# A change to a kernel

A Trainium2 kernel in raw Bass. Each change is traced through the code before it is run; then its result is given, and at the end why.

## The inputs

From the reference program:

~~~python
D_MODEL = 1024
BATCH = 1
SEQ = 256
DEPTH = 1
CHUNK = 64
Q_BLOCK = 128
RWKV_WIDTH = D_MODEL // 2
RWKV_HEAD = 64
RWKV_HEADS = RWKV_WIDTH // RWKV_HEAD
DECAY_LORA = 64
AAA_LORA = 64
GATE_LORA = 128
DIFF_WIDTH = D_MODEL - RWKV_WIDTH
DIFF_HEAD = 64
DIFF_HEADS = DIFF_WIDTH // (2 * DIFF_HEAD)
MEM_LEN = 256
XATTN_HEADS = 4
XATTN_HEAD = D_MODEL // XATTN_HEADS
N_EXPERTS = 32
TOP_K = 4
D_FF = D_MODEL
SWIGLU_LIMIT = 7.0
SWIGLU_ALPHA = 1.702
MOE_BLOCK = 256
NORM_EPS = 1e-5
GN_EPS = 64e-5
RWKV_COL_SIZES = (RWKV_WIDTH, RWKV_WIDTH, RWKV_WIDTH, DECAY_LORA, AAA_LORA, GATE_LORA)
SHIFT_COLS = sum(RWKV_COL_SIZES)
IN_COLS = SHIFT_COLS + 3 * DIFF_WIDTH
kernel_name = "hybrid_rwkv7_diffattn_moe_block"
_drawn_inputs = setup_inputs
def setup_inputs(seed: int = 0) -> dict:
    key = jax.random.key(seed)
    ks = iter(jax.random.split(key, 40))
    L, D, E, F = DEPTH, D_MODEL, N_EXPERTS, D_FF
    nrm = lambda shape, s: jax.random.normal(next(ks), shape, jnp.float32) * s
    ratio = jnp.linspace(0.0, 1.0, RWKV_WIDTH, dtype=jnp.float32)
    return {
        "x": nrm((BATCH, SEQ, D), 1.0),
        "mem": nrm((BATCH, MEM_LEN, D), 1.0),
        "norm1_g": 1.0 + nrm((L, D), 0.02),
        "w_in": nrm((L, D, IN_COLS), D ** -0.5),
        "mu_shift": jax.random.uniform(next(ks), (L, SHIFT_COLS), jnp.float32),
        "w0": (-6.5 + 5.0 * ratio ** 0.9)[None, :] + nrm((L, RWKV_WIDTH), 0.1),
        "w2": nrm((L, DECAY_LORA, RWKV_WIDTH), 0.1 * DECAY_LORA ** -0.5),
        "a0": nrm((L, RWKV_WIDTH), 0.1),
        "a2": nrm((L, AAA_LORA, RWKV_WIDTH), AAA_LORA ** -0.5),
        "g2": nrm((L, GATE_LORA, RWKV_WIDTH), GATE_LORA ** -0.5),
        "k_k": 0.85 + nrm((L, RWKV_WIDTH), 0.02),
        "k_a": 1.0 + nrm((L, RWKV_WIDTH), 0.02),
        "r_k": nrm((L, RWKV_HEADS, RWKV_HEAD), 0.1),
        "lnx_g": 1.0 + nrm((L, RWKV_WIDTH), 0.02),
        "lnx_b": nrm((L, RWKV_WIDTH), 0.02),
        "lam_q1": nrm((L, DIFF_HEAD), 0.1),
        "lam_k1": nrm((L, DIFF_HEAD), 0.1),
        "lam_q2": nrm((L, DIFF_HEAD), 0.1),
        "lam_k2": nrm((L, DIFF_HEAD), 0.1),
        "subln_g": 1.0 + nrm((L, 2 * DIFF_HEAD), 0.02),
        "w_out": nrm((L, D, D), D ** -0.5),
        "norm2_g": 1.0 + nrm((L, D), 0.02),
        "mem_norm_g": 1.0 + nrm((L, D), 0.02),
        "wq_x": nrm((L, D, D), D ** -0.5),
        "wkv_x": nrm((L, D, 2 * D), D ** -0.5),
        "wo_x": nrm((L, D, D), D ** -0.5),
        "norm3_g": 1.0 + nrm((L, D), 0.02),
        "router_w": nrm((L, D, E), D ** -0.5),
        "router_b": nrm((L, E), 0.01),
        "moe_w1": nrm((L, E, D, 2 * F), D ** -0.5),
        "moe_b1": nrm((L, E, 2 * F), 0.01),
        "moe_w2": nrm((L, E, F, D), F ** -0.5),
        "moe_b2": nrm((L, E, D), 0.01),
        "final_g": 1.0 + nrm((D,), 0.02),
    }
def setup_inputs(seed=0):
    import zlib
    import numpy as np
    out = dict(_drawn_inputs(seed))
    spreads = {}
    factors = {'w2': 4.234,
     'k_k': 4.781,
     'k_a': 2.906,
     'lnx_g': 2.67,
     'norm2_g': 5.141,
     'mem_norm_g': 4.244,
     'moe_b1': 38.543,
     'moe_b2': 44.625,
     'final_g': 8.089,
     'norm3_g': 3.971,
     'router_b': 8.0}
    for name, (base, spread) in spreads.items():
        noise = np.random.default_rng([zlib.crc32(name.encode()), seed]).standard_normal(out[name].shape)
        drawn = base * np.exp(spread * noise) if base else spread * noise
        out[name] = __import__('jax').numpy.asarray(drawn.astype(out[name].dtype))
    for name, factor in factors.items():
        out[name] = (out[name] * factor).astype(out[name].dtype)
    return out
~~~

## The kernel

This version passes the check below. Parts that the changes do not touch are left out, as marked.

~~~python
import itertools
from contextlib import ExitStack
import concourse.bass as bass
from concourse import mybir
F32 = mybir.dt.float32
I32 = mybir.dt.int32
U32 = mybir.dt.uint32
ALU = mybir.AluOpType
ACT = mybir.ActivationFunctionType
AX = mybir.AxisListType
P = 128
T = 256
NT = T // P
D = 1024
KC = D // P
# ... lines 16 to 18 left out
HD = 64
SHIFT = 3 * RW + 64 + 64 + 128
DH = 4
XH = 4
E = 32
# ... lines 24 to 28 left out
EPS = 1e-5
GN_EPS = 64e-5
LAMBDA_INIT = 0.8 - 0.6
XSCALE = (D // XH) ** -0.5
# ... lines 33 to 38 left out
SLOTS = 5
# ... lines 40 to 44 left out
BLK = 64
PASSES = T // BLK
ROWS = [("norm1_g", KC), ("mu_shift", SHIFT // P), ("w0", 4), ("a0", 4), ("k_k", 4), ("k_a", 4), ("r_k", 4),
        ("lnx_g", 4), ("lnx_b", 4), ("norm2_g", KC), ("mem_norm_g", KC), ("norm3_g", KC), ("subln_g", 1)]
ROW = {}
NROWS = 0
for _name, _n in ROWS:
    ROW[_name] = NROWS
    NROWS += _n
# ... lines 54 to 59 left out
ORDER = list(PRE_CHUNKS)
def program(nc, a, out):
    with ExitStack() as ctx:
# ... lines 63 to 65 left out
        def sem(name):
            if name not in sems:
                sems[name] = ctx.enter_context(nc.semaphore(name))
            return sems[name]
# ... lines 70 to 72 left out
        ps = ctx.enter_context(nc.psum_tensor("ps", [P, 8, 512], F32))
        def cut(at, *shape):
            n = 1
            for s in shape:
                n *= s
            assert at + n <= NF
            v = arena[:, at:at + n]
            if len(shape) == 2:
                v = v.rearrange("p (a b) -> p a b", a=shape[0])
            if len(shape) == 3:
                v = v.rearrange("p (a b c) -> p a b c", a=shape[0], b=shape[1])
            if len(shape) == 4:
                v = v.rearrange("p (a b c d) -> p a b c d", a=shape[0], b=shape[1], c=shape[2])
            return v
# ... lines 87 to 99 left out
        H0, XT0, E0, P0, AR0, BT0, KT0, BK0, GT0, QD0 = 0, 2048, 4096, 11264, 14848, 16896, 17920, 18944, 20992, 22016
        h = cut(H0, NT, D)
        xT = cut(XT0, KC, T)
        lw, cs, aa, kk, t1, t2 = (cut(E0 + 1024 * n, NP, T) for n in range(6))
        t3 = cut(QD0 + 2048, NP, T)
        pT = cut(P0, SHIFT // P, T)
        rT, kT, vT = (pT[:, 4 * n:4 * n + 4, :] for n in range(3))
# ... lines 107 to 113 stand in the diff
        Zr = cut(E0, NT, NH, 2 * HD)
        Vn, Bn, Kn = (cut(E0 + 2048 + 1024 * n, NT, RW) for n in range(3))
        Zf = cut(E0 + 5120, NT, NH, 2 * HD)
        LGMH = side(4, NT, NH, 4 * P)
        XTb = side(8, NT, NH, P)
        Z1 = side(9, NT, NH, P)
        Lsb = side(9, NT, NH, P)
        Z2 = cut(BK0, NT, NH, P)
        PhiPsi = side(8, NCH, NP, 2 * HD)
        kmT = side(10, KC, T)
        memT = side(3, KC, T)
        memN = side(4, NT, D)
        vm = side(11, NT, D)
        soft = [cut(XT0 + 1024, 2, 512)] * 2 + [side(11, 2, 2, 512)[:, 1]]
        St = cut(BK0, NCH, NP, HD)
# ... lines 129 to 135 stand in the diff
        atT = [cut(P0 + 2048 + 512 * n, 512) for n in range(2)]
        L16, X16, w16 = (cut(E0 + 5120 + 256 * n, SUB, SUB) for n in range(3))
        rk = cut(E0 + 6144, NP, T)
        krs, kra, krb = (cut(KT0 + 256 * n, T) for n in range(3))
# ... lines 140 to 146 stand in the diff
        x2T = cut(E0 + 2048, KC, T)
        oT = cut(E0 + 2048, KC, T)
        px = [cut(P0 + 1024 * n, 2, 2, T) for n in range(XH // 2)]
        pxT = [cut(AR0 + 1024 * n, NT, 2, T) for n in range(XH // 2)]
        x3T = cut(E0, KC, T)
# ... lines 152 to 157 left out
        M0 = P0
# ... lines 159 to 167 left out
        fing = cut(M0 + 4480, D)
        flat = lambda v: v.rearrange("p a b -> p (a b)")
        units = [flat(ring[:, 4 * u:4 * u + 4, :]) for u in range(3)] + [cut(XT0, UNIT), cut(BT0, UNIT)]
        ident = sb("ident", [P, P])
# ... lines 172 to 177 left out
        ones = sb("ones", [P, P])
# ... lines 179 to 181 left out
        prm = sb("prm", [P, NROWS])
        rws = sb("rws", [P, KC, E])
        rbs = sb("rbs", [P, E])
# ... lines 185 to 188 left out
        st = sb("st", [P, 64])
# ... lines 190 to 197 left out
        drained = [sem(f"bank{b}_drained") for b in range(8)]
        where, count = {}, [0] * 8
        def place(name, bank):
            assert name not in where
            count[bank] += 1
# ... lines 203 to 215 stand in the diff
        chunk("in1")
        for n in range(2):
            place(f"lw{n}", 2 + n)
            place(f"la{n}", 4 + n)
            place(f"lg{n}", 6 + n)
# ... lines 221 to 247 left out
        for nm in ("z2", "z3"):
            for g in range(4):
                place(f"{nm}{g}", 2 + g)
# ... lines 251 to 288 left out
        for n in range(XH // 2):
            for i in range(NT):
                place(f"xs{n}{i}", 2 + 2 * n + i)
# ... lines 292 to 306 left out
        def begin(pe, name):
            b, k = where[name]
            if k > 1:
                pe.wait_ge(drained[b], k - 1)
            return ps[:, b, :]
        def done(ins, name):
            ins.then_inc(filled[where[name][0]], 1)
        def product(eng, name):
            b, k = where[name]
            eng.wait_ge(filled[b], k)
            return ps[:, b, :]
        def drain(ins, name):
            ins.then_inc(drained[where[name][0]], 1)
        def taken(eng, name):
            b, k = where[name]
            eng.wait_ge(drained[b], k)
        landed = [sem(f"slot{s}_landed") for s in range(PRE)]
        unit_landed = [sem(f"unit{u}_landed") for u in range(SLOTS)]
        uses = [len(range(u, UNITS_ALL, SLOTS)) for u in range(SLOTS)]
        eused = sem("expert_units_used")
# ... lines 327 to 343 stand in the diff
                e, t = n // PER, n % PER
                src, dst = (w1v[e, t] if t < 2 else w2v[e]), units[n % SLOTS]
                return (dst, src) if half is None else (dst[:, half * H:(half + 1) * H], src[:, half * H:(half + 1) * H])
            def load(n, half=None):
                sp.dma_start(*unit(n, half)).then_inc(unit_landed[n % SLOTS], 16)
            def released(n, half=1):
                e, t = n // PER, n % PER
                if t == 0:
                    sp.wait_ge(eused, 3 * e + half + 1)
                elif half == 0:
                    sp.wait_ge(eused, 3 * e + t + 1)
                else:
                    sp.wait_ge(sem("hid_filled" if t == 1 else "yy_filled"), e + 1)
            early = [1, 4]
            for n, (w, part) in enumerate(PRE_CHUNKS.values()):
                if n >= PRE:
                    product(sp, ORDER[n - PRE])
                sp.dma_start(ring[:, n % PRE, :], a[w][part]).then_inc(landed[n % PRE], 16)
# ... lines 362 to 374 stand in the diff
                        sp.wait_ge(sem("yT_ready"), NT)
                    load(early.pop(0))
            assert not early
            sp.wait_ge(sem("yy_ready"), 1)
            for c in range(2):
                sp.dma_start(yy[c * BLK:c * BLK + E, :], a["moe_b2"][0][:, c * 512:(c + 1) * 512]).then_inc(sem("b2_in"), 16)
            sp.wait_ge(sem("cross_through"), 1)
            load(2)
            product(sp, "kv7")
            product(sp, "wo2")
            product(sp, "wo3")
            load(0)
            for g in range(4):
                sp.dma_start(b1a[g * E:(g + 1) * E, :], a["moe_b1"][0][:, g * 512:(g + 1) * 512]).then_inc(sem("b1_in"), 16)
            sp.dma_start(fing[:, :], a["final_g"].unsqueeze(0).to_broadcast([P, D])).then_inc(sem("fing_in"), 16)
            product(sp, "logit1")
            load(3)
            for n in range(SLOTS, UNITS_ALL - 1):
                if n in SPLIT:
# ... lines 394 to 396 left out
                    sp.dma_start(*unit(n, 1)).then_inc(sem(f"unit{n}_rest_landed"), 16)
# ... lines 398 to 402 left out
            sp.dma_start(*unit(UNITS_ALL - 1, 1)).then_inc(sem("last_rest_landed"), 16)
            sp.wait_ge(sem("npass_ready"), 1)
            np_ = sp.value_load(npass[0:1, 0:1], min_val=1, max_val=PASSES)
            with sp.If(np_ > 1):
                with sp.Fori(1, np_) as q:
                    sp.wait_ge(sem("yy_filled"), q * E)
                    for n in range(UNITS_ALL):
                        if n >= SLOTS:
                            e, t = (n - SLOTS) // PER, (n - SLOTS) % PER
                            if t == 0:
                                sp.wait_ge(eused, q * (3 * E) + (3 * e + 2))
                            else:
                                sp.wait_ge(sem("hid_filled" if t == 1 else "yy_filled"), q * E + (e + 1))
# ... lines 416 to 418 left out
                    sp.dma_start(*unit(UNITS_ALL - 1, 1)).then_inc(sem("last_rest_landed"), 16)
            for i in range(NT):
                for c in range(2):
                    sp.wait_ge(sem("y_ready"), 2 * i + c + 1)
                    sp.dma_start(out[0, i * P:(i + 1) * P, c * 512:(c + 1) * 512], h[:, i, c * 512:(c + 1) * 512])\
                      .then_inc(sem("out_written"), 16)
            sp.wait_ge(sem("out_written"), 64)
        @block.gpsimd
        def _(pool):
            g = nc.gpsimd
            n = [0]
            def link(ins):
                n[0] += 1
                ins.then_inc(sem("pool_step"), 1)
                pool.wait_ge(sem("pool_step"), n[0])
            link(g.memset(ident[:, :], 0.0))
            link(g.affine_select(out=ident[:, :], in_=ident[:, :], compare_op=ALU.not_equal, fill=1.0, base=0,
                                 pattern=[[-1, P]], channel_multiplier=1))
            pool.sem_inc(sem("ident_ready"), 1)
            g.memset(ones[:, :], 1.0).then_inc(sem("ones_ready"), 1)
# ... lines 439 to 481 left out
            product(pool, "ksum")
# ... lines 483 to 485 left out
        @block.scalar
        def _(act):
            s = nc.scalar
            n = [0]
            def link(ins):
# ... lines 491 to 507 stand in the diff
                src = product(act, name)
                drain(s.activation(dst, view(src) if view else src, ACT.Copy), name)
            two = lambda v: v.rearrange("p (a b) -> p a b", a=2)
            def unshifted(m):
                src = two(product(act, f"in{m}"))
                for q in range(2):
                    j = 2 * m + q
                    s.activation(pT[:, j, :], src[:, q, :], ACT.Identity, scale=mu1[:, j:j + 1]).then_inc(sem("unshifted_ready"), 1)
# ... lines 516 to 523 left out
            for m in range(2):
                for (z, dst, b0) in (("lw", lw, 0), ("la", aa, 4)):
                    src = two(product(act, f"{z}{m}"))
                    for q in range(2):
                        j = 2 * m + q
                        ins = s.activation(dst[:, j, :], src[:, q, :], ACT.Tanh, bias=w0h[:, b0 + j:b0 + j + 1], scale=0.5)
                        if q == 0:
                            link(ins)
                    drain(ins, f"{z}{m}")
# ... lines 533 to 549 left out
            for i in range(NT):
                for q in range(2):
                    copy(Lsb[:, i, q:NH:2, :], f"L{i}{q}", lambda v: v.rearrange("p (h k) -> p h k", h=NP))
                    taken(act, f"L{i}{q}")
# ... lines 554 to 575 left out
            four = lambda v: v.rearrange("p (h k) -> p h k", h=4)
            for q in range(4):
                copy(Z1[:, q // 2, 4 * (q % 2):4 * (q % 2) + 4, :], f"z1{q}", four)
            def exps(u):
# ... lines 580 to 582 left out
                if u == 1:
                    product(act, "at0")
                for c in range(2):
                    src = ps[:, where[f"sc{u}{c}"][0], :]
                    for m, hh in enumerate(heads):
# ... lines 588 to 592 left out
                    drain(ins, f"sc{u}{c}")
                    taken(act, f"sc{u}{c}")
                act.sem_inc(sem("dexp_ready"), 1)
            def head_outputs(u):
# ... lines 597 to 600 left out
                for hh in heads:
                    link(s.activation(osq[:, :], odn[:, i, hh * P:(hh + 1) * P], ACT.Square,
                                      accum_out=st[:, 8 + 4 * i + hh:9 + 4 * i + hh]))
# ... lines 604 to 625 left out
            for i in range(NT):
                for hh in range(DH):
                    link(s.activation(odn[:, i, hh * P:(hh + 1) * P], odn[:, i, hh * P:(hh + 1) * P], ACT.Copy,
                                      scale=st[:, 8 + 4 * i + hh:9 + 4 * i + hh]))
# ... lines 630 to 633 left out
            for i in range(NT):
                o = product(act, f"odT{i}")
                drain(s.activation(xT[:, NP:KC, i * P:(i + 1) * P], four(o), ACT.Copy, scale=lam[:, 5:6]), f"odT{i}")
            act.wait_ge(sem("centred_ready"), 1)
            for hh in range(NH):
                link(s.activation(osq[:, 0:HD], Yn[:, 0, hh * HD:(hh + 1) * HD], ACT.Square, accum_out=st[:, 16 + hh:17 + hh]))
# ... lines 640 to 643 left out
            o = four(product(act, "ynT1"))
            for j in range(NP):
                r = ROW["lnx_g"] + j
                ins = s.activation(xT[:, j, P:T], o[:, j, :], ACT.Identity, scale=prm[:, r:r + 1], bias=prm[:, r + 4:r + 5])
                if j < NP - 1:
                    link(ins)
            drain(ins, "ynT1")
# ... lines 651 to 655 left out
            for m in range(XH // 2):
                for i in range(NT):
                    act.wait_ge(sem("xmax_ready"), 2 * m + i + 1)
                    src = two(ps[:, where[f"xs{m}{i}"][0], :])
                    for q in range(2):
                        col = 4 * m + 2 * i + q
                        ins = s.activation(px[m][:, i, q, :], src[:, q, :], ACT.Exp, scale=st[:, 36 + i:37 + i], bias=xst[:, col:col + 1],
                                           accum_out=xst[:, 8 + col:9 + col])
                        if q == 0:
                            link(ins)
                    drain(ins, f"xs{m}{i}")
# ... lines 667 to 672 left out
            for nm in ("wo2", "wo3", "h2T0", "h2T1"):
                taken(act, nm)
# ... lines 675 to 677 left out
            for i in range(NT):
                s.activation(rt[:, 24 + 4 * i:28 + 4 * i], rt[:, 8 * i:8 * i + 4], ACT.Exp, bias=rt[:, 16 + i:17 + i],
                             accum_out=rt[:, 18 + i:19 + i]).then_inc(sem("gexp_ready"), 1)
            product(act, "gateT")
            s.activation(GT[:, :], ps[:, where["gateT"][0], 0:T], ACT.Copy).then_inc(sem("GT_ready"), 1)
# ... lines 683 to 697 left out
            for i in range(NT):
                act.wait_ge(sem("h_ready"), 3 + i)
                s.activation(cut(P0 + i * D, D), h[:, i, :], ACT.Square, accum_out=st[:, 32 + i:33 + i]).then_inc(sem("out_stat_ready"), 1)
        @block.tensor
        def _(pe):
            t = nc.tensor
            def weights(label):
# ... lines 705 to 715 stand in the diff
                            yield
                    if q == 0:
# ... lines 718 to 725 stand in the diff
                o = begin(pe, label)
                for i in range(NT):
                    before(i)
                    for k in range(KC):
                        ins = t.matmul(o[:, i * WCOL:(i + 1) * WCOL], src[:, k, i * P:(i + 1) * P], w[:, k, :],
                                       start=(k == 0), stop=(k == KC - 1))
                done(ins, label)
            def turn4(name, srcs):
                o = begin(pe, name)
                for q, v in enumerate(srcs):
                    ins = t.transpose(o[:, q * P:(q + 1) * P], v, ident[:, :])
                done(ins, name)
# ... lines 738 to 758 stand in the diff
            pe.wait_ge(sem("const_ready"), 1)
            o = begin(pe, "ksum")
            for j in range(NP):
                ins = t.matmul(o[0:NH, 0:T], hsel[:, j, :], t2[:, j, :], start=(j == 0), stop=(j == NP - 1))
            done(ins, "ksum")
            turned("in1", xT)
# ... lines 765 to 767 left out
            for m in range(2):
                for nm, lo, hi, lw_, rhs in (("lw", 0, 64, lora, 12), ("la", 64, 128, lora, 12), ("lg", 0, 128, g2s, 13)):
                    o = begin(pe, f"{nm}{m}")
# ... lines 771 to 773 left out
                    done(ins, f"{nm}{m}")
            turned("in4", xT)
            pe.wait_ge(sem("knorm_ready"), 1)
            for m in range(2):
                o = begin(pe, f"kb{m}")
                for q in range(2):
                    ins = t.matmul(o[:, q * T:(q + 1) * T], hselT[:, 2 * m + q, :], krs[0:NH, :], start=True, stop=True)
                done(ins, f"kb{m}")
            for m in (5, 7, 8, 9, 10):
                turned(f"in{m}", xT)
            pe.wait_ge(sem("ab_ready"), 1)
            for i in range(NT):
                tok = slice(i * P, (i + 1) * P)
                oL = [begin(pe, f"L{i}{q}") for q in range(2)]
                for hh in range(NH):
                    j, q = hh // 2, hh % 2
                    rows = slice(q * HD, (q + 1) * HD)
                    ins = t.matmul(oL[q][:, j * P:(j + 1) * P], AR[rows, j, i, 0, :], BT[rows, j, tok], start=True, stop=True)
                    if j == NP - 1:
                        done(ins, f"L{i}{q}")
            pe.wait_ge(sem("ops_ready"), 1)
            for i in range(NT):
                tok = slice(i * P, (i + 1) * P)
                turn4(f"nat{i}0", [AR[:, j, i, 0, :] for j in range(NP)])
                turn4(f"nat{i}1", [vT[:, j, tok] for j in range(NP)])
                turn4(f"nat{i}2", [Bd[:, j, tok] for j in range(NP)])
                turn4(f"nat{i}3", [Kd[:, j, tok] for j in range(NP)])
                if i == 0:
                    natural("in11", xT)
            def chunk_products(i):
                tok = slice(i * P, (i + 1) * P)
                for hh in range(NH):
                    j, q = hh // 2, hh % 2
                    rows = slice(q * HD, (q + 1) * HD)
                    ar = AR[rows, j, i, :, :].rearrange("p a b -> p (a b)")
                    o = begin(pe, f"LGMH{i}{hh}")
                    t.matmul(o[:, 0:T], BT[rows, j, tok], ar, start=True, stop=True)
# ... lines 811 to 818 stand in the diff
            for m in range(2):
                o = begin(pe, f"bo{m}")
                done(t.matmul(o[:, :], onesbd[:, :], rk[:, 2 * m:2 * m + 2, :].rearrange("p a b -> p (a b)"), start=True, stop=True), f"bo{m}")
            def scores(u):
                i, heads = UNITS[u]
                w = P * (i + 1)
                o = [begin(pe, f"sc{u}{c}") for c in range(2)]
                for m, hh in enumerate(heads):
                    for c in range(2):
                        rows = slice(c * HD, (c + 1) * HD)
                        ins = t.matmul(o[c][:, m * w:(m + 1) * w], qd[rows, hh, i * P:(i + 1) * P], kd[rows, hh, 0:w], start=True, stop=True)
                        if m == len(heads) - 1:
                            done(ins, f"sc{u}{c}")
            def turn_weights(u):
                pe.wait_ge(sem("attn_ready"), u + 1)
                turn4(f"at{u}", [soft[u][:, 0, m * P:(m + 1) * P] for m in range(4)])
            def values(u):
                i, heads = UNITS[u]
                oo = begin(pe, f"od{u}")
                taken(pe, f"at{u}")
                for m, hh in enumerate(heads):
# ... lines 840 to 842 left out
                done(ins, f"od{u}")
            for i in range(NT):
                o = begin(pe, f"MV{i}")
                for hh in range(NH):
                    if hh == 0:
                        taken(pe, f"LGMH{i}7")
                        taken(pe, f"LGMH{i}6")
                        taken(pe, f"LGMH{i}5")
                        taken(pe, f"LGMH{i}4")
                        taken(pe, f"nat{i}1")
                    ins = t.matmul(o[:, hh * HD:(hh + 1) * HD], LGMH[:, i, hh, 2 * P:3 * P], Vn[:, i, hh * HD:(hh + 1) * HD],
                                   start=True, stop=True)
                done(ins, f"MV{i}")
            pe.wait_ge(sem("XT_in"), 16 * (P // SUB))
            def pairs(nm, left, right, before):
                for g in range(4):
                    before(g)
                    o = begin(pe, f"{nm}{g}")
# ... lines 861 to 863 left out
                    done(ins, f"{nm}{g}")
            pairs("z1", lambda i, hh: XTb[:, i, hh, :], lambda i, hh: Zr[:, i, hh, :], lambda g: taken(pe, f"MV{g // 2}"))
            for m in range(7, 13):
                taken(pe, f"in{m}")
            scores(0)
            pairs("z2", lambda i, hh: LGMH[:, i, hh, 0:P], lambda i, hh: Z1[:, i, hh, :], lambda g: taken(pe, f"z1{g}"))
            pairs("z3", lambda i, hh: XTb[:, i, hh, :], lambda i, hh: Z2[:, i, hh, :], lambda g: taken(pe, f"z2{g}"))
            for q in range(4):
                taken(pe, f"z3{q}")
            for i in range(NT):
                tok = slice(i * P, (i + 1) * P)
                o = begin(pe, f"Rh{i}")
# ... lines 876 to 879 left out
                done(ins, f"Rh{i}")
                o = begin(pe, f"yz{i}")
# ... lines 882 to 885 left out
                done(ins, f"yz{i}")
# ... lines 887 to 889 left out
            for i in range(NT):
                chunks = [c for c in range(4 * i, 4 * i + 4) if c < NCH - 1]
                os_ = {c: begin(pe, f"PP{c}") for c in chunks}
                for j in range(NP):
                    for step, c, q in itertools.product(range(3), chunks, range(2)):
# ... lines 895 to 911 left out
            for i in range(NT):
                oy = [begin(pe, f"Y{i}{q}") for q in range(2)]
                for c in range(4 * i, 4 * i + 4):
# ... lines 915 to 918 left out
                    if 0 < c < NCH - 1:
                        taken(pe, f"PP{c}")
                        o = [begin(pe, f"S{c}{q}") for q in range(2)]
                        for j in range(NP):
                            for q in range(2):
                                rows = slice(q * HD, (q + 1) * HD)
# ... lines 925 to 930 left out
                    for j in range(NP):
                        for q in range(2):
                            rows = slice(q * HD, (q + 1) * HD)
# ... lines 934 to 951 left out
            for m in range(4):
                natural(f"out{m}", xT, lambda i: pe.wait_ge(sem("yT_ready"), i + 1))
# ... lines 954 to 1000 left out
            pe.wait_ge(sem("router_in"), 32)
# ... lines 1002 to 1036 left out
            def scatter():
                for i in range(NT):
                    for c in range(2):
                        rows = slice(c * BLK, (c + 1) * BLK)
# ... lines 1041 to 1061 left out
            def expert(it, j, landings, q_, last=False):
# ... lines 1063 to 1076 left out
                for u in range(2):
                    w = arrived(u)
                    for k in range(4 * u, 4 * u + 4):
                        for b in range(2):
                            for c in range(2):
                                f0 = (k % 4) * SLOT + b * F + c * 512
                                col = (k % 4) * P + (k // 4) * BLK
                                ins = t.matmul(ps[c * BLK:(c + 1) * BLK, 4 + b, :], xeT[:, col:col + BLK], w[:, f0:f0 + 512],
                                               start=False, stop=(k == KC - 1), skip_group_check=True)
# ... lines 1086 to 1097 left out
                for m in range(4):
                    ins = t.transpose(ps[:, 7, m * P:(m + 1) * P], ac[:, m * P:(m + 1) * P], ident[:, :])
# ... lines 1100 to 1104 left out
                for k in range(KC):
                    col = (k % 4) * P + (k // 4) * BLK
                    for c in range(2):
                        f0 = k * D + c * 512
                        ins = t.matmul(ps[c * BLK:(c + 1) * BLK, 7, :], acT[:, col:col + BLK], w[:, f0:f0 + 512],
                                       start=(k == 0), stop=(k == KC - 1), skip_group_check=True)
# ... lines 1111 to 1130 left out
            for i in range(NT):
                for c in range(2):
                    rows = slice(c * BLK, (c + 1) * BLK)
                    ins = t.matmul(ps[:, 2 * i + c, :], GT[rows, i * P:(i + 1) * P], yy[rows, :], start=False, stop=True,
# ... lines 1135 to 1137 left out
        def _(dve):
            v = nc.vector
            n = [0]
            def link(ins):
                n[0] += 1
                ins.then_inc(sem("dve_step"), 1)
                dve.wait_ge(sem("dve_step"), n[0])
            def dlink(ins, name):
                drain(ins, name)
                taken(dve, name)
            four = lambda x: x.rearrange("p (h k) -> p h k", h=4)
            two = lambda x: x.rearrange("p (a b) -> p a b", a=2)
            def rsqrt(y, x, s1, s2):
                link(v.tensor_scalar(s1, x, -0.5, None, ALU.mult))
                link(v.tensor_scalar(y.bitcast(I32), x.bitcast(I32), -0.5, 1597463007.0, ALU.mult, ALU.add))
                for _ in range(3):
                    link(v.tensor_tensor(s2, y, y, ALU.mult))
                    link(v.tensor_tensor(s2, s2, s1, ALU.mult))
                    link(v.scalar_tensor_tensor(out=y, in0=s2, scalar=1.5, in1=y, op0=ALU.add, op1=ALU.mult))
            def rstd(c0, c1, width, eps):
# ... lines 1158 to 1185 stand in the diff
                src = two(product(dve, f"in{m}"))
                shifts[0] += 1
                dve.wait_ge(sem("unshifted_ready"), 2 * shifts[0])
                for q in range(2):
                    j = 2 * m + q
                    mu = prm[:, ROW["mu_shift"] + j:ROW["mu_shift"] + j + 1]
                    ins = v.scalar_tensor_tensor(out=pT[:, j, 1:T], in0=src[:, q, 0:T - 1], scalar=mu, in1=pT[:, j, 1:T],
# ... lines 1193 to 1195 left out
                dlink(ins, f"in{m}")
                dve.sem_inc(sem("shifted_ready"), 1)
            pr = lambda nm, j: prm[:, ROW[nm] + j:ROW[nm] + j + 1]
            shift(2)
            shift(3)
            for j in range(NP):
                ins = v.tensor_scalar(kk[:, j, :], kT[:, j, :], pr("k_k", j), None, ALU.mult)
# ... lines 1203 to 1214 stand in the diff
            dve.sem_inc(sem("lam_sum_ready"), 1)
            shift(0)
            o = product(dve, "ksum")
            dlink(v.tensor_scalar(krs[0:NH, :], o[0:NH, 0:T], 1e-24, None, ALU.max), "ksum")
            rsqrt(krs[0:NH, :], krs[0:NH, :], kra[0:NH, :], krb[0:NH, :])
            dve.sem_inc(sem("knorm_ready"), 1)
            shift(1)
            for m in range(2):
                taken(dve, f"lw{m}")
# ... lines 1224 to 1233 left out
            for m in range(2):
                taken(dve, f"la{m}")
            link(v.tensor_scalar(aa[:, :, :], aa[:, :, :], 0.5, 0.5, ALU.mult, ALU.add))
            for m in range(2):
                o = two(product(dve, f"kb{m}"))
                kv = kk[:, 2 * m:2 * m + 2, :]
                dlink(v.tensor_tensor(kv, o, kv, ALU.mult), f"kb{m}")
# ... lines 1241 to 1246 left out
            product(dve, "lg1")
            for j in range(NP):
                ins = v.tensor_tensor(t34[:, j], tail[:, j, :].unsqueeze(2).to_broadcast([P, NCH, CH]), cs4[:, j], ALU.subtract)
# ... lines 1250 to 1269 left out
            for i in range(NT):
                o = product(dve, f"nat{i}2")
                drain(v.tensor_copy(Bn[:, i, :], o), f"nat{i}2")
                o = product(dve, f"nat{i}3")
                drain(v.tensor_copy(Kn[:, i, :], o), f"nat{i}3")
            def masked(i):
                for hh in range(NH):
                    o = product(dve, f"LGMH{i}{hh}")
                    drain(v.tensor_tensor(LGMH[:, i, hh, :], o, masks[:, :, :].rearrange("p a b -> p (a b)"), ALU.mult), f"LGMH{i}{hh}")
# ... lines 1279 to 1281 left out
            for r in range(1, SUB):
                link(v.tensor_tensor(w16[:, 0:r, 0:r], X16[:, 0:r, 0:r], L16[:, r:r + 1, 0:r].to_broadcast([P, r, r]), ALU.mult))
                link(v.reduce_sum(X16[:, 0:r, r:r + 1], w16[:, 0:r, 0:r], AX.X))
            dve.sem_inc(sem("X16_ready"), 1)
            for j in range(NP):
                ins = v.scalar_tensor_tensor(out=rk[:, j, :], in0=rT[:, j, :], scalar=pr("r_k", j), in1=kT[:, j, :],
# ... lines 1288 to 1291 left out
            for m in range(2):
                o = two(product(dve, f"bo{m}"))
                dlink(v.tensor_tensor(bv[:, 2 * m:2 * m + 2, :], o, vT[:, 2 * m:2 * m + 2, :], ALU.mult), f"bo{m}")
            link(v.tensor_scalar(lam[:, 5:6], prm[:, ROW["subln_g"]:ROW["subln_g"] + 1], 1.0 - LAMBDA_INIT, None, ALU.mult))
# ... lines 1296 to 1325 left out
            for q in range(4):
                i, h0 = q // 2, 4 * (q % 2)
                o = four(product(dve, f"z3{q}"))
                drain(v.tensor_tensor(Zf[:, i, h0:h0 + 4, :], o, Z1[:, i, h0:h0 + 4, :], ALU.add), f"z3{q}")
            for i in range(NT):
                o = four(product(dve, f"Rh{i}"))
                drain(v.tensor_tensor(RhT[:, :, i * P:(i + 1) * P], o, AR[:, :, i, 1, :], ALU.add), f"Rh{i}")
# ... lines 1333 to 1357 left out
            for c in range(1, NCH - 1):
# ... lines 1359 to 1361 left out
                for q in range(2):
                    rows = slice(q * HD, (q + 1) * HD)
# ... lines 1364 to 1396 left out
            def take_half(s, q, dst, g):
                for i in range(NT):
                    nm = f"{s}T{2 * i + q}"
                    o = four(product(dve, nm))
                    drain(v.tensor_tensor(dst[:, 4 * q:4 * q + 4, i * P:(i + 1) * P], o, gbc(g, 4 * q, 4), ALU.mult), nm)
# ... lines 1402 to 1432 left out
            for m in range(XH // 2):
                for i in range(NT):
                    nm = f"xp{m}{i}"
# ... lines 1436 to 1445 left out
            v.tensor_copy(onehot[:, :], identE[:, 0:1].to_broadcast([P, BLK])).then_inc(sem("onehot_ready"), 1)
            dve.wait_ge(sem("router_in"), 32)
            for i in range(NT):
                drain(v.scalar_tensor_tensor(out=lg[:, i, :], in0=product(dve, f"logit{i}")[:, 0:E], scalar=st[:, 6 + i:7 + i],
# ... lines 1450 to 1476 left out
            v.tensor_copy(selg[:, :, :].rearrange("p i (q c) -> p i q c", q=2)[:, :, :, 0:E],
                          gate[:, :, :].unsqueeze(2).to_broadcast([P, NT, 2, E])).then_inc(sem("gates_ready"), 1)
            o = product(dve, "pos")
# ... lines 1480 to 1483 left out
            for i in range(NT):
                v.tensor_scalar(sel[:, i, :], iota[:, 0:BLK], postv[i][:, 0:1], st[:, 6 + i:7 + i], ALU.is_equal, ALU.mult).then_inc(sem("sel_ready"), 1)
# ... lines 1486 to 1490 left out
            dlink(v.tensor_copy(npass[0:1, 0:1], rt[0:1, 49:50]), "pos")
# ... lines 1492 to 1495 left out
            r = ROW["norm3_g"]
            gains = prm[:, r:r + KC].rearrange("p (c m) -> p m c", c=2).unsqueeze(3).to_broadcast([P, 4, 2, BLK])
# ... lines 1498 to 1503 left out
            with dve.Fori(0, np_) as q_:
                with dve.Fori(0, E) as e:
# ... lines 1506 to 1511 left out
                    for i in range(NT):
                        v.tensor_scalar(sel[:, i, :], iota[:, 0:BLK], postv[i][:, bass.ds(it + 1, 1)], st[:, 6 + i:7 + i], ALU.is_equal, ALU.mult)\
# ... lines 1514 to 1517 left out
                    v.tensor_copy(onehot[:, :], identE[:, bass.ds(e + 1, 1)].to_broadcast([P, BLK])).then_inc(sem("onehot_ready"), 1)
# ... lines 1519 to 1536 left out
            rstd(32, 34, D, EPS)
            dve.wait_ge(sem("fing_in"), 16)
            for i in range(NT):
                for c in range(2):
                    cols = slice(c * 512, (c + 1) * 512)
                    v.scalar_tensor_tensor(out=h[:, i, cols], in0=h[:, i, cols], scalar=st[:, 32 + i:33 + i], in1=fing[:, cols],
                                           op0=ALU.mult, op1=ALU.mult).then_inc(sem("y_ready"), 1)
_INS = ["x", "mem", "norm1_g", "w_in", "mu_shift", "w0", "w2", "a0", "a2", "g2", "k_k", "k_a", "r_k", "lnx_g", "lnx_b",
        "lam_q1", "lam_k1", "lam_q2", "lam_k2", "subln_g", "w_out", "norm2_g", "mem_norm_g", "wq_x", "wkv_x", "wo_x",
        "norm3_g", "router_w", "router_b", "moe_w1", "moe_b1", "moe_w2", "moe_b2", "final_g"]
def kernel(**inputs):
    import numpy as _np
    import concourse.bacc as _bacc
    from concourse import mybir as _mybir
    from concourse.bass_utils import run_bass_kernel_spmd as _run
    nc = _bacc.Bacc("TRN2", target_bir_lowering=False, num_devices=1)
    arrays, aps = {}, {}
    def in_chunks(v):
        return v[0].reshape(KC, P, -1, WCOL).transpose(2, 1, 0, 3).reshape(-1, P, SLOT)
    packed = {name: in_chunks for name in ("wkv_x", "w_in", "w_out", "wq_x", "wo_x")} | {
# ... lines 1557 to 1564 stand in the diff
    out = nc.dram_tensor("out_0", (1, T, D), F32, kind="ExternalOutput").ap()
    program(nc, aps, out)
    r = _run(nc, [arrays], core_ids=[0])
    return r.results[0]["out_0"]
~~~

## The check

Each version is built for the chip and then run in the instruction-level simulator with its race detector on. The run must end, and the outputs must be finite and agree with the reference within bounds. A version can fail by a data race, a semaphore race, a deadlock, NaN or inf, wrong values, a read of memory that it has not written, or a refusal by the build. The simulator fills memory that was never written with NaN and refuses most reads of bytes that still belong to an earlier tile.

## Change 1, to the kernel above

~~~diff
--- before.py
+++ after.py
@@ -107,7 +107,7 @@
         AR = cut(AR0, NP, NT, 2, P)
         BT, KT = cut(BT0, NP, T), cut(KT0, NP, T)
         Bd, Kd = cut(BK0, NP, T), cut(BK0 + 1024, NP, T)
-        xs = cut(BK0, NT, D)
+        xdiag, mdiag = (cut(BK0 + NT * P * n, NT, P) for n in range(2))
         gT = cut(GT0, NP, T)
         qd, kd = cut(QD0, DH, T), cut(QD0 + 1024, DH, T)
         vd = cut(QD0 + 2048, NT, RW)
@@ -129,7 +129,6 @@
         RhT = cut(BT0, NP, T)
         Y0 = cut(KT0, NT, RW)
         Yn = cut(P0 + 1024, NT, RW)
-        prow = cut(GT0, P)[0:NROWS, :]
         lamv = cut(GT0 + 256, 4, HD)
         lora = cut(QD0 + 2048, RW)
         g2s = cut(QD0 + 2560, RW)
@@ -140,7 +139,7 @@
         odn = cut(XT0, NT, RW)
         dsq = cut(P0 + 3072, 512)
         osq = side(11, P)
-        squares = cut(P0, D)
+        squares, squares2 = cut(P0, D), cut(P0 + D, D)
         sd = cut(P0 + 3072, NP, HD)
         bv = rT
         qx = cut(E0, KC, T)
@@ -203,13 +202,10 @@
             where[name] = (bank, count[bank])
         def chunk(label, bank=None):
             place(label, ORDER.index(label) % 2 if bank is None else bank)
-        for n in range(4):
-            place(f"xT{n}", 2 + n)
-        place("prm", 6)
+        place("x_factors", 2)
         chunk("in2")
         chunk("in3")
-        for n in range(4):
-            place(f"memT{n}", 2 + n)
+        place("mem_factors", 3)
         chunk("in6")
         chunk("in0")
         place("ksum", 6)
@@ -327,17 +323,13 @@
         def gbc(name, n0, n):
             r = ROW[name] + n0
             return prm[:, r:r + n].unsqueeze(2).to_broadcast([P, n, P])
-        def rows_dma(eng, rows):
-            for name, n in rows:
-                src = a[name]
-                src = src[0].rearrange("h n -> (h n)") if name == "r_k" else src[0]
-                eng.dma_start(prow[ROW[name]:ROW[name] + n, :], src.rearrange("(r p) -> r p", p=P)).then_inc(sem("rows_in"), 16)
         block = ctx.enter_context(nc.Block())
         @block.sync
         def _(sp):
             for i in range(NT):
                 sp.dma_start(h[:, i, :], a["x"][0, i * P:(i + 1) * P, :]).then_inc(sem(f"x{i}_in"), 16)
-            rows_dma(sp, ROWS[7:])
+            sp.dma_start(xT.rearrange("p k t -> p (k t)"), a["x_turned"]).then_inc(sem("xT_in"), 16)
+            sp.dma_start(prm[:, :], a["rows"]).then_inc(sem("rows_in"), 16)
             w1v, w2v = a["moe_w1"], a["moe_w2"]
             H = UNIT // 2
             def unit(n, half=None):
@@ -362,13 +354,13 @@
                 if n == 1:
                     sp.dma_start(memN[:, :, :], a["mem"][0].rearrange("(i p) d -> p i d", p=P)).then_inc(sem("mem_in"), 16)
                 if n == 2:
+                    sp.dma_start(memT.rearrange("p k t -> p (k t)"), a["mem_turned"]).then_inc(sem("memT_in"), 16)
                     sp.dma_start(lora[0:64, :], a["w2"][0]).then_inc(sem("lora_in"), 16)
                     sp.dma_start(lora[64:128, :], a["a2"][0]).then_inc(sem("lora_in"), 16)
                     sp.dma_start(g2s[:, :], a["g2"][0]).then_inc(sem("lora_in"), 16)
                     sp.dma_start(rws[:, :, :], a["router_w"][0].rearrange("(k p) e -> p k e", p=P)).then_inc(sem("router_in"), 16)
-                    sp.dma_start(rbs[:, :], a["router_b"].to_broadcast([P, E])).then_inc(sem("router_in"), 16)
-                    for m, name in enumerate(("lam_q1", "lam_k1", "lam_q2", "lam_k2")):
-                        sp.dma_start(lamv[:, m, :], a[name].to_broadcast([P, HD])).then_inc(sem("lam_in"), 16)
+                    sp.dma_start(rbs[:, :], a["router_b"]).then_inc(sem("router_in"), 16)
+                    sp.dma_start(lamv.rearrange("p m k -> p (m k)"), a["lam_rows"]).then_inc(sem("lam_in"), 16)
                 if n >= ORDER.index("out0") + PRE and early:
                     if n == ORDER.index("out0") + PRE:
                         sp.wait_ge(sem("mixers_through"), 1)
@@ -491,17 +483,15 @@
                 n[0] += 1
                 ins.then_inc(sem("act_step"), 1)
                 act.wait_ge(sem("act_step"), n[0])
-            rows_dma(act, ROWS[0:7])
             def sumsq(src, col):
                 for i in range(NT):
                     link(s.activation(squares[:, :], src[:, i, :], ACT.Square, accum_out=st[:, col + i:col + i + 1]))
                 act.sem_inc(sem("stat_ready"), 1)
             act.wait_ge(sem("ones_ready"), 1)
             link(s.activation(st[:, 63:64], ones[:, 0:1], ACT.Square))
-            for i in range(NT):
-                act.wait_ge(sem(f"x{i}_in"), 16)
-                link(s.activation(squares[:, :], h[:, i, :], ACT.Square, accum_out=st[:, 2 + i:3 + i]))
-                act.sem_inc(sem("x_stat_ready"), 1)
+            act.wait_ge(sem("x0_in"), 16)
+            s.activation(squares[:, :], h[:, 0, :], ACT.Square, accum_out=st[:, 2:3]).then_inc(sem("x_stat_ready"), 1)
+            act.wait_ge(sem("x_stat_ready"), 1)
             act.wait_ge(sem("mem_in"), 16)
             sumsq(memN, 0)
             def copy(dst, name, view=None):
@@ -705,11 +695,13 @@
                 n = ORDER.index(label)
                 pe.wait_ge(landed[n % PRE], 16 * (n // PRE + 1))
                 return ring[:, n % PRE, :].rearrange("p (k n) -> p k n", k=KC)
-            def turned_parts(label, src):
+            def turned_parts(label, src, before=lambda k: None):
                 w = weights(label)
                 o = begin(pe, label)
                 for q in range(2):
                     for k in range(KC):
+                        if q == 0:
+                            before(k)
                         ins = t.matmul(o[:, q * T:(q + 1) * T], w[:, k, q * P:(q + 1) * P], src[:, k, :],
                                        start=(k == 0), stop=(k == KC - 1))
                         if k == KC // 2 - 1:
@@ -718,8 +710,8 @@
                         yield
                 done(ins, label)
                 yield
-            def turned(label, src):
-                for _ in turned_parts(label, src):
+            def turned(label, src, before=lambda k: None):
+                for _ in turned_parts(label, src, before):
                     pass
             def natural(label, src, before=lambda i: None):
                 w = weights(label)
@@ -738,21 +730,17 @@
             def turn_half(s, q, src):
                 for i in range(NT):
                     turn4(f"{s}T{2 * i + q}", [src[:, i, (4 * q + m) * P:(4 * q + m + 1) * P] for m in range(4)])
-            def turn_rows(s, src):
-                for i in range(NT):
-                    pe.wait_ge(sem(f"{s}_scaled"), i + 1)
-                    for q in range(2):
-                        turn4(f"{s}T{2 * i + q}", [src[:, i, (4 * q + m) * P:(4 * q + m + 1) * P] for m in range(4)])
-            pe.wait_ge(sem("ident_ready"), 1)
-            turn_rows("x", xs)
-            pe.wait_ge(sem("rows_in"), 16 * len(ROWS))
-            o = begin(pe, "prm")
-            done(t.transpose(o[:, 0:NROWS], prow[:, :], ident[0:NROWS, 0:NROWS]), "prm")
-            for q in range(4):
-                taken(pe, f"xT{q}")
-            turned("in2", xT)
+            def factors(nm, diag):
+                pe.wait_ge(sem(f"{nm}_diag_ready"), 1)
+                o = begin(pe, f"{nm}_factors")
+                for i in range(NT):
+                    ins = t.matmul(o[:, i * P:(i + 1) * P], ones[:, :], diag[:, i, :], start=True, stop=True)
+                done(ins, f"{nm}_factors")
+            pe.wait_ge(sem("ones_ready"), 1)
+            factors("x", xdiag)
+            turned("in2", xT, lambda k: pe.wait_ge(sem("xT_ready"), k + 1))
             turned("in3", xT)
-            turn_rows("mem", memN)
+            factors("mem", mdiag)
             turned("in6", xT)
             turned("in0", xT)
             pe.wait_ge(sem("kksq_ready"), 1)
@@ -811,8 +799,7 @@
                     done(t.matmul(o[:, T:2 * T], KT[rows, j, tok], ar, start=True, stop=True), f"LGMH{i}{hh}")
             chunk_products(0)
             natural("in12", xT)
-            for q in range(4):
-                taken(pe, f"memT{q}")
+            pe.wait_ge(sem("memT_ready"), 1)
             turned("kv0", memT)
             chunk_products(1)
             pe.wait_ge(sem("rk_ready"), 1)
@@ -1158,28 +1145,33 @@
                 x = st[:, c0:c1]
                 link(v.tensor_scalar(x, x, 1.0 / width, eps, ALU.mult, ALU.add))
                 rsqrt(x, x, wk[:, 0:c1 - c0], wk[:, 32:32 + c1 - c0])
-            def take_rows(s, dst, g):
-                for i in range(NT):
-                    for q in range(2):
-                        nm = f"{s}T{2 * i + q}"
-                        o = four(product(dve, nm))
-                        drain(v.tensor_tensor(dst[:, 4 * q:4 * q + 4, i * P:(i + 1) * P], o, gbc(g, 4 * q, 4), ALU.mult), nm)
-            for i in range(NT):
-                dve.wait_ge(sem("x_stat_ready"), i + 1)
-                rstd(2 + i, 3 + i, D, EPS)
-                v.tensor_scalar(xs[:, i, :], h[:, i, :], st[:, 2 + i:3 + i], None, ALU.mult).then_inc(sem("x_scaled"), 1)
-            o = product(dve, "prm")
-            for q in range(4):
-                product(dve, f"xT{q}")
-            dlink(v.tensor_copy(prm[:, :], o[:, 0:NROWS]), "prm")
-            take_rows("x", xT, "norm1_g")
+            def spread(nm, c0, diag):
+                rstd(c0, c0 + NT, D, EPS)
+                for i in range(NT):
+                    ins = v.tensor_scalar(diag[:, i, :], ident[:, :], st[:, c0 + i:c0 + i + 1], None, ALU.mult)
+                ins.then_inc(sem(f"{nm}_diag_ready"), 1)
+            def scale_turned(nm, dst, g, then):
+                o = product(dve, f"{nm}_factors")[:, 0:T]
+                for k in range(KC):
+                    r = ROW[g] + k
+                    ins = v.scalar_tensor_tensor(out=dst[:, k, :], in0=dst[:, k, :], scalar=prm[:, r:r + 1], in1=o,
+                                                 op0=ALU.mult, op1=ALU.mult)
+                    then(k, ins)
+            dve.wait_ge(sem("x1_in"), 16)
+            v.scalar_tensor_tensor(out=squares2[:, :], in0=h[:, 1, :], scalar=1.0, in1=h[:, 1, :], op0=ALU.mult, op1=ALU.mult,
+                                   accum_out=st[:, 3:4]).then_inc(sem("x1_stat_ready"), 1)
+            dve.wait_ge(sem("x1_stat_ready"), 1)
+            dve.wait_ge(sem("x_stat_ready"), 1)
+            dve.wait_ge(sem("ident_ready"), 1)
+            spread("x", 2, xdiag)
+            dve.wait_ge(sem("xT_in"), 16)
+            dve.wait_ge(sem("rows_in"), 16)
+            scale_turned("x", xT, "norm1_g", lambda k, ins: ins.then_inc(sem("xT_ready"), 1))
             link(v.tensor_scalar(mu1[:, :], prm[:, ROW["mu_shift"]:ROW["mu_shift"] + 14], -1.0, 1.0, ALU.mult, ALU.add))
             dve.sem_inc(sem("mu_ready"), 1)
             link(v.tensor_scalar(w0h[:, :], prm[:, ROW["w0"]:ROW["w0"] + 8], 0.5, None, ALU.mult))
             dve.wait_ge(sem("stat_ready"), 1)
-            rstd(0, 2, D, EPS)
-            for i in range(NT):
-                v.tensor_scalar(memN[:, i, :], memN[:, i, :], st[:, i:i + 1], None, ALU.mult).then_inc(sem("mem_scaled"), 1)
+            spread("mem", 0, mdiag)
             dve.wait_ge(sem("const_ready"), 1)
             shifts = [0]
             def shift(m):
@@ -1203,12 +1195,16 @@
             link(ins)
             link(v.tensor_tensor(t2[:, :, :], kk[:, :, :], kk[:, :, :], ALU.mult))
             dve.sem_inc(sem("kksq_ready"), 1)
-            take_rows("mem", memT, "mem_norm_g")
+            dve.wait_ge(sem("memT_in"), 16)
+            scale_turned("mem", memT, "mem_norm_g",
+                         lambda k, ins: drain(ins, "mem_factors") if k == KC - 1 else None)
+            taken(dve, "mem_factors")
+            dve.sem_inc(sem("memT_ready"), 1)
             shift(6)
             dve.wait_ge(sem("gd_tanh_ready"), 1)
             link(v.tensor_scalar(pT[:, 13, :], pT[:, 13, :], 0.5, 0.5, ALU.mult, ALU.add))
             dve.sem_inc(sem("gd_ready"), 1)
-            dve.wait_ge(sem("lam_in"), 64)
+            dve.wait_ge(sem("lam_in"), 16)
             for m in range(2):
                 link(v.tensor_tensor(lamv[:, 2 * m, :], lamv[:, 2 * m, :], lamv[:, 2 * m + 1, :], ALU.mult))
                 link(v.reduce_sum(lam[:, m:m + 1], lamv[:, 2 * m, :], AX.X))
@@ -1557,8 +1553,17 @@
         "moe_w1": lambda v: v[0].reshape(E, 2, 4, P, 2 * F).transpose(0, 1, 3, 2, 4).reshape(E, 2, P, UNIT),
         "moe_w2": lambda v: v[0].reshape(E, KC, P, D).transpose(0, 2, 1, 3).reshape(E, P, UNIT),
     }
-    for name in _INS:
-        v = _np.asarray(inputs[name])
+    rows = [_np.asarray(inputs[name]).reshape(n, P) for name, n in ROWS]
+    extra = {
+        "x_turned": _np.asarray(inputs["x"])[0].reshape(T, KC, P).transpose(2, 1, 0).reshape(P, KC * T),
+        "mem_turned": _np.asarray(inputs["mem"])[0].reshape(T, KC, P).transpose(2, 1, 0).reshape(P, KC * T),
+        "rows": _np.concatenate(rows, axis=0).T,
+        "router_b": _np.broadcast_to(_np.asarray(inputs["router_b"]).reshape(1, E), (P, E)),
+        "lam_rows": _np.broadcast_to(_np.concatenate([_np.asarray(inputs[n]).reshape(1, HD) for n in
+                                                      ("lam_q1", "lam_k1", "lam_q2", "lam_k2")], axis=1), (P, 4 * HD)),
+    }
+    for name in [n for n in _INS if n not in extra and n not in ROW and not n.startswith("lam_")] + list(extra):
+        v = extra[name] if name in extra else _np.asarray(inputs[name])
         v = _np.ascontiguousarray(packed[name](v) if name in packed else v)
         arrays[f"in_{name}"] = v
         aps[name] = nc.dram_tensor(f"in_{name}", v.shape, _mybir.dt.from_np(v.dtype), kind="ExternalInput").ap()
~~~

### Trace

1. Hunks in order.
- Buffers: `xs` goes; `xdiag, mdiag` take 256 columns each at `BK0`. `prow` goes. `squares2` is added at `P0 + D`.
- Placement: `xT0..3`, `prm` and `memT0..3` (banks 2-6) go; `x_factors` takes bank 2 and `mem_factors` bank 3.
- `rows_dma` goes; SP loads `xT` (`xT_in`), `prm` (`rows_in`) and, at n == 2, `memT` (`memT_in`), `rbs`, `lamv` (`lam_in`, now 16).
- ACT squares only row block 0; block 1 moves to DVE.
- PE: `turned` gains `before`; `turn_rows` becomes `factors`; the `kv0` gate becomes `memT_ready`.
- DVE: `take_rows` becomes `spread` and `scale_turned`.
- Host: packed `x_turned`, `mem_turned`, `rows`, `router_b`, `lam_rows`.

2. Host shapes. `x_turned` is reshape(256, 8, 128).transpose(2, 1, 0), so element [p, k, t] = x[t, 128k + p], which is the layout of `xT`. `rows` is [NROWS, 128] transposed, so column r holds entry r of `ROWS`, as `ROW` indexes it. r_k (1, 8, 64) reshapes to (4, 128) and subln_g to (1, 128). `lam_rows` is [128, 256], the order q1, k1, q2, k2 of `lamv`. The dropped names are no longer read through `a[...]` in the printed lines. These agree.

3. Overlays. `xdiag` covers 18944..19199 and `mdiag` 19200..19455, inside the old `xs`. `Bd` shares these columns; could it overwrite `mdiag` while PE reads it? Printed DVE code passes `product(dve, "mem_factors")` before `shift(6)`, and `ab_ready` comes much later, so DVE has seen PE finish. `squares2` covers P0+1024..2047, that is `pT` j = 4..7. ACT writes j = 4, 5 only after `product(act, "in2")`, which follows `xT_ready`, which follows `x1_stat_ready`. Both overlays are ordered.

4. Statistics. ACT: `s.activation(... h[:, 0, :] ... accum_out=st[:, 2:3]).then_inc(sem("x_stat_ready"), 1)`. DVE: `accum_out=st[:, 3:4]).then_inc(sem("x1_stat_ready"), 1)`. DVE waits for both at 1 before `spread("x", 2, xdiag)`, whose `rstd(2, 4, ...)` reads columns 2 and 3. It also waits `ident_ready` before reading `ident`. The accumulator on `scalar_tensor_tensor` sums the squares if the accumulation is an add; the Trainium skill does not say for this instruction, so a small doubt stays there.

5. `spread` writes two blocks and increments only on the second. The Vector queue is strict FIFO by the Trainium skill's PSUM page, and the increment sits on the later engine instruction, so PE's `wait_ge(sem("x_diag_ready"), 1)` follows both blocks.

6. `factors`: lhsT = `ones` [128, 128], rhs = diag block i, so every output row holds the diagonal, factor[t] in column t of 256 columns, inside one bank. `ones_ready` is awaited. PE no longer waits for `ident_ready`, but `x_diag_ready` follows DVE's own wait on it, so later transposes are covered.

7. `scale_turned("x", xT, ...)`: per k, in0 = `dst[:, k, :]` in SBUF, in1 = o in PSUM, scalar = a `prm` column. One tensor input from PSUM is legal. DVE has waited `xT_in` 16 and `rows_in` 16. PE's `before(k)` in q = 0 waits `xT_ready` at k + 1: trip 0 waits 1, trip 4 waits 5, trip 7 waits 8; eight increments exist. `in2` can run.

8. Now the bank counters. Is each new product also released? `begin` does `if k > 1: pe.wait_ge(drained[b], k - 1)`, and only `drain` increments `drained[b]`. For the memory, `then` is `lambda k, ins: drain(ins, "mem_factors") if k == KC - 1 else None`: bank 3 gets its 1. For x, `then` is `lambda k, ins: ins.then_inc(sem("xT_ready"), 1)`: all eight increments go to `xT_ready` and none to `drained[2]`. The lines after that call (`mu1`, `mu_ready`, `w0h`) do not drain `x_factors` either.

9. Who takes bank 2 next? Placements after the change run: `x_factors` (2, k = 1), in2, in3, `mem_factors` (3), in6, in0, `ksum` (6), in1, then `place(f"lw{n}", 2 + n)`. The chunks without a bank argument use `ORDER.index(label) % 2`, banks 0 and 1. So `lw0` is bank 2, k = 2. `o = begin(pe, f"{nm}{m}")` for `lw0` therefore waits `drained[2] >= 1`.

10. Can anything else raise `drained[2]`? Only a drain of a name placed in bank 2. The next such drain is ACT's `drain(ins, f"lw{m}")`, which follows `product(act, "lw0")`, a wait for `filled[2] >= 2`. PE raises `filled[2]` to 2 in `done(ins, "lw0")`, after the blocked `begin`. Later bank-2 names stand behind `lw0` on PE's queue. Left-out lines are unchanged and cannot name `x_factors`, a name the change adds. Before the change, `take_rows` drained `xT0` in bank 2, so the count was whole. PE therefore waits for ACT, and ACT for PE: a closed cycle on every schedule.

11. Does PE reach that point? in2, in3, `factors("mem", mdiag)`, in6, in0, `ksum` and in1 come before. `mem_factors` is first in bank 3 and has no wait; `ksum` is now first in bank 6, since `prm` is gone. `mdiag` needs `stat_ready`, from `sumsq(memN, 0)` after `mem_in`, loaded at n == 1. These proceed.

12. Remaining places. `lam_in` 16 matches one DMA; `router_in` still totals 32; `kv0` waits `memT_ready` 1, raised after `taken(dve, "mem_factors")`. `memT` is now written at n == 2 rather than by DVE; the definition of `side` is left out, so its neighbours cannot be checked in full, though `memN` at `side(4)` is loaded just before.

13. Weighing. The missing release of bank 2 is certain on every schedule and stops PE at `lw0`. The accumulator semantics and the placement of `memT` are only possible concerns, and wrong values would be compared only after a run that ends. The forecast is a hang, with PE waiting on `bank2_drained` and ACT on the fill of bank 2.

Verdict before the run: it deadlocks (chance of passing: 4 in 100).

### Result

The version deadlocked.

~~~text
DeadlockException: Deadlock detected!
simulate(): machine quiescent with 44 timeline(s) still parked — deadlock:
  core 0 I-1320: parked on SemWait { wait: SyncWait { sync_type: semaphore, id: 110, ant_name: Some("bank2_drained"), wait_mode: sem_ge_imm, wait_value: Some(1), wait_reg: None }, receive_overhead_ns: 29 }
  core 0 I-3638: parked on SemWait { wait: SyncWait { sync_type: semaphore, id: 110, ant_name: Some("bank2_drained"), wait_mode: sem_ge_imm, wait_value: Some(2), wait_reg: None }, receive_overhead_ns: 11 }
  core 0 I-4543: parked on SemWait { wait: SyncWait { sync_type: semaphore, id: 96, ant_name: Some("barrier_Pool_Activation_PE_DVE_SP_gather"), wait_mode: sem_ge_imm, wait_value: Some(4), wait_reg: None }, receive_overhead_ns: 8 }
[cut]
~~~

## Trying a fix

Steps 8 to 10 found it. I-1320, parked on `bank2_drained` at 1, fits PE's `begin` of `lw0`; I-3638, at 2, likely DVE's `taken`. The message is cut. The repair must release `x_factors` once, after its last reader; `mem_factors` and `ksum` already release.

~~~diff
--- before.py
+++ after.py
@@ -1168,4 +1168,6 @@
             dve.wait_ge(sem("rows_in"), 16)
             scale_turned("x", xT, "norm1_g", lambda k, ins: ins.then_inc(sem("xT_ready"), 1))
+            dve.wait_ge(sem("xT_ready"), KC)
+            dve.sem_inc(drained[where["x_factors"][0]], 1)
             link(v.tensor_scalar(mu1[:, :], prm[:, ROW["mu_shift"]:ROW["mu_shift"] + 14], -1.0, 1.0, ALU.mult, ALU.add))
             dve.sem_inc(sem("mu_ready"), 1)
~~~

DVE waits until all eight `xT_ready` increments have arrived, so its last read of bank 2 is finished before the single release. PE can then begin `lw0`, and ACT's drain of `lw0` brings the count to 2, as `where` numbers it. The wait needs only DVE's own work, so it adds no cycle. The remaining risk is a fault hidden until now: the accumulator of row block 1, or an overlay in a left-out line. Chance of passing: 87 in 100.

The patched version passed the check.

The run confirms that the one missing release caused the deadlock and that no second fault lay behind it in the simulator; the patched version was not run on a chip. The patch cures the fault and keeps the change whole.

## Why change 1 failed

The rule comes from the code: each placed product that another follows in its bank must be drained once. Before the change `take_rows` did this by draining `xT0` in that bank. The wait in the repair makes the bare `sem_inc` itself follow the reads, since the Trainium skill's PSUM page says a sequencer-only increment can fire before earlier engine work completes; here PE's waits on `xT_ready` in in2 already cover those reads. A chip would hang too, since its semaphore waits are equally unsatisfiable; not run.

The trace in hindsight. Steps 8 to 10 decided it, and the runs bear them out. One phrase is false: step 12 says `memT` is written at n == 2 "rather than by DVE", but `scale_turned("mem", memT, ...)` still writes it, scaling in place what the DMA loaded. The verdict did not rest on it. The patched version settles for the simulator the doubts of step 4, on the accumulator of `scalar_tensor_tensor`, and of step 12, on where `memT` lies, since the repair touches neither. Step 10 rested partly on left-out lines, arguing soundly that unchanged lines cannot name `x_factors`; step 12 left `side` open.

To carry over. When a change replaces the products placed in a PSUM bank under counted fill and drain semaphores, check that the bank's drained count is raised once for each new product that another follows there, after that product's last read has finished, and compute what the bank's next user waits for.
